# A change to a kernel

A Trainium2 kernel in Tile. Each change is traced through the code before it is run; then its result is given, and at the end why.

## The inputs

From the reference program:

~~~python
D_MODEL = 1024
BATCH = 1
SEQ = 256
DEPTH = 2
CTX_LEN = 256
GRID_W = 64
DA_HEADS = 6
DA_DIM = 32
DA_VDIM = 2 * DA_DIM
MLA_HEADS = 6
MLA_NOPE = 64
MLA_ROPE = 32
MLA_VDIM = 64
MLA_Q_RANK = 256
MLA_KV_RANK = 128
RET_HEADS = 4
RET_DIM = 64
RET_CHUNK = 128
DA_WIDTH = DA_HEADS * DA_VDIM
MLA_WIDTH = MLA_HEADS * MLA_VDIM
RET_WIDTH = RET_HEADS * RET_DIM
MIX_WIDTH = DA_WIDTH + MLA_WIDTH + RET_WIDTH
IN_SPLIT_SIZES = (DA_HEADS * 2 * DA_DIM, DA_HEADS * 2 * DA_DIM, DA_HEADS * DA_VDIM,
                  MLA_Q_RANK, MLA_KV_RANK, MLA_ROPE,
                  RET_WIDTH, RET_WIDTH, RET_WIDTH, RET_WIDTH)
IN_COLS = sum(IN_SPLIT_SIZES)
ATTN_ROT_DIM = 32
ROPE_BASE = 10000.0
Q_BLOCK = 128
N_EXPERTS = 16
N_GROUPS = 4
EXPERTS_PER_GROUP = N_EXPERTS // N_GROUPS
TOPK_GROUP = 1
TOP_K = 2
D_EXPERT = 512
ROUTED_SCALE = 1.0
N_MOD = 6
ALPHA = (2 * DEPTH) ** 0.25
BETA = (8 * DEPTH) ** -0.25
LN_EPS = 1e-5
RMS_EPS = 1e-6
~~~

The reference program's inputs, by name, type and shape:

~~~text
x: float32 [1, 256, 1024]
c: float32 [1, 1024]
ctx: float32 [1, 256, 1024]
c_ctx: float32 [1024]
w_ada: float32 [2, 1024, 6144]
b_ada: float32 [2, 6144]
w_in: float32 [2, 1024, 2592]
da_lambda: float32 [2, 4, 32]
da_subln: float32 [2, 64]
mla_q_norm: float32 [2, 256]
mla_w_uq: float32 [2, 256, 576]
mla_kv_norm: float32 [2, 128]
mla_w_ukv: float32 [2, 128, 768]
ret_decay_f: float32 [2, 4]
ret_decay_b: float32 [2, 4]
w_out: float32 [2, 1024, 1024]
ln1_g: float32 [2, 1024]
ln1_b: float32 [2, 1024]
router_w: float32 [1024, 16]
router_b: float32 [16]
exp_w1: float32 [2, 16, 1024, 512]
exp_w3: float32 [2, 16, 1024, 512]
exp_w2: float32 [2, 16, 512, 1024]
ln2_g: float32 [2, 1024]
ln2_b: float32 [2, 1024]
~~~

## The kernel

This version passes the check below. Parts that the changes do not touch are left out, as marked.

~~~python
import math
from contextlib import ExitStack
import numpy as np
import concourse.bass as bass
import concourse.tile as tile
from concourse import mybir
F32 = mybir.dt.float32
F32R = mybir.dt.float32r
BF = mybir.dt.bfloat16
I32 = mybir.dt.int32
AF = mybir.ActivationFunctionType
ALU = mybir.AluOpType
AX = mybir.AxisListType
# ... lines 14 to 17 left out
LN_EPS = 1e-5
# ... lines 19 to 21 left out
BIG = 8192.0
# ... lines 23 to 89 left out
    slots = np.array([s for plan in PLANS for s in sum(plan, [])])
# ... lines 91 to 95 left out
class Stream:
# ... lines 97 to 100 left out
        self.tiles = {}
# ... lines 102 to 104 left out
    def add_ring(self, pool, bufs, tag, limit, halves=False, most=None):
        self.rings.append({"pool": pool, "free": bufs, "bufs": bufs, "tag": tag, "limit": limit, "halves": halves})
        self.pump(most)
    def drop_ring(self):
        r = self.rings.pop()
        assert r["free"] == r["bufs"], (r["free"], r["bufs"])
# ... lines 111 to 137 left out
    def take(self):
# ... lines 139 to 159 left out
def build(tc, x_in, ctx_in, wada, win, wout, wexp, wqkv, rw, prm_in, bro_in, lnr, cst_in, out, dbg=None):
# ... lines 161 to 163 left out
    V, A = Engine(nc.vector, load, "V"), Engine(nc.scalar, load, "A")
    G, T, S = nc.gpsimd, nc.tensor, nc.sync
# ... lines 166 to 179 left out
        for _, w in CHUNKS:
# ... lines 181 to 195 left out
    def want_exp(l):
        def part(t, lo, hi):
            ss = slots_of(l, t)
# ... lines 199 to 230 left out
    ws = Stream(nc, aps, widths)
    ws.known = marks["known", 0]
    cp = es.enter_context(tc.tile_pool(name="cp", bufs=1))
    ring = es.enter_context(tc.tile_pool(name="ring", bufs=1))
    hlp = es.enter_context(tc.tile_pool(name="hlp", bufs=4))
# ... lines 236 to 245 left out
    def C(name):
        o, n = CST[name]
        return cst[:, o:o + n]
# ... lines 249 to 254 left out
    ident = C("ident")
    eps_l = cp.tile([128, 1], F32, name="eps_l")
# ... lines 257 to 259 left out
    mean_of = cp.tile([128, 1], F32, name="mean_of")
    V.memset(mean_of, 1.0 / 1024)
    tab = cp.tile([128, 1], F32, name="tab")
# ... lines 263 to 265 left out
    def copy(out, in_, eng=None):
        if eng is None:
            n = int(np.prod(out.shape[1:]))
            eng = "A" if load["A"] + n / 1.2 + 170 < load["V"] + n / 0.96 + 70 else "V"
        if eng == "A":
            A.copy(out, in_)
        else:
            V.tensor_copy(out, in_)
    def level():
        load["A"] = load["V"] = 0.0
    def acc():
        return ps.tile([128, 512], F32, tag="acc", name="acc", bufs=2)
    def tpb():
        return ps.tile([128, 512], F32, tag="tp", name="tp", bufs=2)
    def sbig():
        return ps.tile([128, 1024], F32, tag="s", name="s", bufs=2)
# ... lines 282 to 288 left out
        T.matmul(o, lhsT=lh, rhs=rh, start=start, stop=False, skip_group_check=True)
        T.matmul(o, lhsT=lh, rhs=rl, start=False, stop=False, skip_group_check=True)
        T.matmul(o, lhsT=ll, rhs=rh, start=False, stop=stop, skip_group_check=True)
# ... lines 292 to 312 left out
        A.activation(t1, t1, AF.Exp, scale=-1.0)
        V.tensor_scalar_add(t2, t1, 1.0)
        A.activation(t3, t2, AF.Ln)
        V.tensor_scalar(ueq, t2, 1.0, None, op0=ALU.is_equal)
# ... lines 317 to 374 left out
        tp = tpb()
# ... lines 376 to 394 left out
        nc.scalar.dma_start(dst, bass.AP(tensor=src.tensor, offset=src.offset, ap=[[0, 128], [1, 1024]]))
    def spread(dst, src, q0, scale=1.0):
# ... lines 397 to 408 left out
    def lnrow(dst, which, l, queue=None):
        src = lnr[which, l]
        (queue or nc.scalar).dma_start(dst, bass.AP(tensor=src.tensor, offset=src.offset, ap=[[0, 128], [1, 1024]]))
    class Norm:
        def __init__(self, pool, n, bufs=2):
            self.st = pool.tile([128, n, 2, 6], F32, tag="bst", name="bst", bufs=bufs)
            self.mv = pool.tile([128, n, 2], F32, tag="bmv", name="bmv", bufs=bufs)
# ... lines 416 to 419 left out
        def finish(self, shift):
            mv, rs = self.mv, self.rs
# ... lines 422 to 446 left out
            h = p.tile([128, 8, w], F32R, tag="A", name=nm + "H")
# ... lines 448 to 478 left out
    def attention(l, mx, at, hH, hL, mix):
        last = l == DEPTH - 1
        NT = 2 if last else 4
        W = NT * 128
        tiles = range(NT)
# ... lines 484 to 523 left out
        ss = at.tile([128, 2, 4], F32, name="ss")
# ... lines 525 to 556 left out
        kT = mx.tile([96, 6, 512], F32, tag="A", name="kT")
# ... lines 558 to 632 left out
        sums = at.tile([128, NT, 16], F32, name="sums")
# ... lines 634 to 636 left out
        def mean_square(b):
            sq = at.tile([128, 512], F32, tag="w5", name="sq", bufs=3)
# ... lines 639 to 684 left out
                KK = [hlp.tile([128, 2, 512], F32R, tag="wh", name="KK") for _ in range(2)]
                QF = [hlp.tile([128, 2, 512], F32R, tag="wl", name="QF") for _ in range(2)]
# ... lines 687 to 755 left out
        dx = hlp.tile([128, 2, 512], F32, tag="wh", name="dx")
# ... lines 757 to 766 left out
        for d_, (lp, lgx, tab, pc) in enumerate(((lpf, lgf, "cp1", "rp"), (lpb, lgb, "cm", "p"))):
# ... lines 768 to 774 left out
        for dst, src, c0 in ((rkT, zkv, 0), (rqT, zqg, 0), (gT, zqg, 256)):
# ... lines 776 to 801 left out
        stt = hlp.tile([128, 1024], F32, tag="wl", name="ST")
# ... lines 803 to 888 left out
    def second_norm(l):
        xT, x2 = x1t["T"][:, 0], x1t["t"]
        for k in range(8):
            V.tensor_scalar(xT[:, k], xT[:, k], gains("ln2g", l)[:, k:k + 1], gains("ln2b", l)[:, k:k + 1], op0=ALU.mult,
                            op1=ALU.add)
        for i in range(2):
            for n in range(2):
                tp = tpb()
                for k in range(4):
                    T.transpose(tp[:, 128 * k:128 * k + 128], xT[:, 4 * n + k, 128 * i:128 * i + 128], ident)
                copy(x2[:, i, 512 * n:512 * n + 512], tp)
    mixer = Mix(0)
    at_stack = ExitStack()
    at = at_stack.enter_context(tc.tile_pool(name="at0", bufs=1, side="right"))
    xs = []
    for i in range(4):
        t = at.tile([128, 1024], F32, tag="P" if i < 3 else "AT", name="xs", bufs=3 if i < 3 else 2)
        nc.scalar.dma_start(t, (x_in if i < 2 else ctx_in)[128 * (i % 2):128 * (i % 2) + 128, :])
        xs.append(t)
# ... lines 908 to 915 left out
    for l in range(DEPTH):
        last = l == DEPTH - 1
        NT = 2 if last else 4
        W = NT * 128
        tiles = range(NT)
        ns = 1 if last else 2
        if l:
            at_stack = ExitStack()
            at = at_stack.enter_context(tc.tile_pool(name=f"at{l}", bufs=1, side="right"))
# ... lines 925 to 929 left out
        def wout_half(pool, tags):
            for half in range(2):
                raw = ws.take()
                for q in range(2):
                    pieces.append(split(raw[:, 1024 * q:1024 * q + 1024], 1024, pool, tags))
                ws.done()
        wout_half(None, ("wh", "wl"))
        by_time = (0, 1, 2, 6, 7, 3, 4, 5)
        for b in by_time:
            copy(mH[:, b, :], mix[:, b, :])
# ... lines 940 to 946 left out
        lnp = lns.enter_context(tc.tile_pool(name=f"lnp{l}", bufs=1))
# ... lines 948 to 954 left out
        wo = wos.enter_context(tc.tile_pool(name=f"wo{l}", bufs=4, side="right"))
        wout_half(wo, ("oh", "ol"))
        rowt = []
        for s in range(ns):
            for a in range(3):
                t = lnp.tile([128, 1024], F32, name=f"row{a}{s}")
                row(t, l, a, s)
                rowt.append(t)
        rws = lnp.tile([128, ns, 8, 32], F32, name="rws")
        csum = lnp.tile([128, ns, 32], F32, name="csum")
        tp = tpb()
        for s in range(ns):
            for a in range(2):
                G.tensor_tensor(rws[:, s, :, 16 * a:16 * a + 16], rwt, rt_of[l][:, 1 + a, s].unsqueeze(2).to_broadcast([128, 8, 16]),
                                op=ALU.mult)
            for k in range(8):
                T.matmul(tp[:, 32 * s:32 * s + 32], lhsT=one.to_broadcast([128, 128]), rhs=rws[:, s, k],
                         start=(k == 0), stop=(k == 7), skip_group_check=True)
        V.tensor_copy(csum.rearrange("p s c -> p (s c)"), tp[:, :32 * ns])
        lgt = acc()
        lgs = lnp.tile([128, NT, 16], F32, name="lgs")
        rbs = ExitStack()
        for i in tiles:
            st = i // 2
            m2r, gpr, bpr = rowt[3 * st:3 * st + 3]
# ... lines 980 to 982 left out
            xT = lnp.tile([128, 8, 128], F32, tag="xT", name="xT", bufs=2)
            halves = [slice(512 * n, 512 * n + 512) for n in range(2)]
            os_ = []
            for n in range(2):
                o = acc() if n else sbig()[:, 0:512]
                os_.append(o)
# ... lines 989 to 993 left out
            if i == NT - 1:
# ... lines 995 to 1003 left out
                ws.rings[0]["limit"] = marks[l]
                ws.add_ring(ringb, RB[l][0], "w", marks[l], most=None if last else 2)
                if last:
                    ws.add_ring(hlp, 4, ("wh", "wl"), marks[l], True)
            for n, c in enumerate(halves):
                tn = lnp.tile([128, 512], F32, tag="tn", name="tn", bufs=3)
                V.tensor_mul(tn, os_[n], m2r[:, c])
                V.scalar_tensor_tensor(xn[:, c], xn[:, c], ALPHA, tn, op0=ALU.mult, op1=ALU.add)
                tp = tpb()
                for k in range(4):
                    T.transpose(tp[:, 128 * k:128 * k + 128], xn[:, 512 * n + 128 * k:512 * n + 128 * k + 128], ident)
                A.copy(xT[:, 4 * n:4 * n + 4, :], tp.rearrange("p (k t) -> p k t", t=128))
                for k in range(4 * n, 4 * n + 4):
                    T.matmul(lgt[:, 16 * i:16 * i + 16], lhsT=xT[:, k, :], rhs=rws[:, st, k, 0:16], start=(k == 0),
                             stop=(k == 7), skip_group_check=True)
                nrm.half(0, n, xn[:, c])
            mean, rs, shift = nrm.finish(True)[0]
            lg_ = lgs[:, i]
            V.scalar_tensor_tensor(lg_, csum[:, st, 0:16], mean, lgt[:, 16 * i:16 * i + 16], op0=ALU.mult, op1=ALU.subtract)
            V.tensor_scalar(lg_, lg_, rs, -1.0, op0=ALU.mult, op1=ALU.mult)
            V.tensor_tensor(lg_, lg_, csum[:, st, 16:32], op=ALU.add)
            if i == NT - 1:
                A.activation(tab, rs, AF.Sigmoid)
            A.activation(xn, xn, AF.Identity, bias=shift, scale=rs)
            for c, eng in zip(halves, (V, G)):
                eng.tensor_tensor(h2[:, c], xn[:, c], gpr[:, c], op=ALU.mult)
                eng.tensor_tensor(h2[:, c], h2[:, c], bpr[:, c], op=ALU.add)
            if not last:
                nc.scalar.dma_start(h2d[128 * i:128 * i + 128, :], h2)
                if i == NT - 1:
                    ws.pump(after=h2[:, 1023:1024])
        rp_ = rbs.enter_context(tc.tile_pool(name=f"rt{l}", bufs=1, side="right"))
        def small(name, shape, dt=F32):
            return rp_.tile([128] + shape, dt, name=name)
        scr = small("scr", [NT, 16])
        A.activation(scr, lgs, AF.Sigmoid)
        if not last:
            xT = x1t["T"]
            ab = lnp.tile([128, 2, 8], F32, name="ab")
            for a, g in enumerate(("ln1g", "ln1b")):
                V.tensor_scalar_mul(ab[:, a], gains(g, l), ALPHA)
            for k in range(8):
                tp = tpb() if k % 2 else sbig()[:, 0:512]
                for i in tiles:
                    T.transpose(tp[:, 128 * i:128 * i + 128], x1[:, i, 128 * k:128 * k + 128], ident)
                A.activation(xT[:, :, k], tp.rearrange("p (s t) -> p s t", s=2), AF.Identity, bias=ab[:, 1, k:k + 1],
                             scale=ab[:, 0, k:k + 1])
        lns.close()
        ring2 = hps.enter_context(tc.tile_pool(name=f"ringc{l}", bufs=1))
        ws.add_ring(ring2, RB[l][1], "w", marks[l], most=None if last else 0)
        cho = small("cho", [NT, 16])
        V.tensor_tensor(cho, scr, B("rb")[:, None, :].to_broadcast([128, NT, 16]), op=ALU.add)
# ... lines 1056 to 1066 left out
        V.tensor_tensor(g2, g2, g3, op=ALU.max)
# ... lines 1068 to 1070 left out
        def first_max(v, desc, n, outm):
            V.reduce_max(r1, v, axis=AX.X)
            V.tensor_tensor(outm, v, r1.unsqueeze(2).to_broadcast([128, NT, n]), op=ALU.is_equal)
            V.tensor_tensor(outm, outm, desc[:, None, :].to_broadcast([128, NT, n]), op=ALU.mult)
            V.reduce_max(r1, outm, axis=AX.X)
            V.tensor_tensor(outm, outm, r1.unsqueeze(2).to_broadcast([128, NT, n]), op=ALU.is_equal)
        gm = small("gm", [NT, 4])
        first_max(gsv, C("gdesc"), 4, gm)
        cm = small("cm", [NT, 16])
        cmv = cm.rearrange("p i (g e) -> p (i g) e", e=4)
        gb = gm.rearrange("p i g -> p (i g)").unsqueeze(2).to_broadcast([128, NT * 4, 4])
        V.tensor_tensor(cmv, cho.rearrange("p i (g e) -> p (i g) e", e=4), gb, op=ALU.mult)
        gneg = small("gneg", [NT * 4])
        V.tensor_scalar(gneg, gm.rearrange("p i g -> p (i g)"), 1e30, -1e30, op0=ALU.mult, op1=ALU.add)
        V.tensor_tensor(cmv, cmv, gneg.unsqueeze(2).to_broadcast([128, NT * 4, 4]), op=ALU.add)
        o1 = small("o1", [NT, 16])
        o2 = small("o2", [NT, 16])
        first_max(cm, C("edesc"), 16, o1)
        V.scalar_tensor_tensor(cm, o1, -2e30, cm, op0=ALU.mult, op1=ALU.add)
        first_max(cm, C("edesc"), 16, o2)
# ... lines 1091 to 1094 left out
        pp = acc()
        for i in tiles:
            T.matmul(pp[:, 16 * i:16 * i + 16], lhsT=tri_b, rhs=seb[:, i, :], start=True, stop=(i == 0),
                     skip_group_check=True)
            for j in range(i):
                T.matmul(pp[:, 16 * i:16 * i + 16], lhsT=ones_b, rhs=seb[:, j, :], start=False, stop=(j == i - 1),
                         skip_group_check=True)
        for j in tiles:
            T.matmul(pp[:, 16 * NT:16 * NT + 16], lhsT=ones_b, rhs=seb[:, j, :], start=(j == 0), stop=(j == NT - 1))
        per_expert = small("pos1", [NT, 16])
        V.scalar_tensor_tensor(per_expert, pp[:, :16 * NT].rearrange("p (i e) -> p i e", e=16), 1.0, se, op0=ALU.add,
                               op1=ALU.mult)
        def CL(name):
            return C(name)[:, 16 * l:16 * l + 16]
        def on_tiles(pos, p):
            n = pos.shape[2]
            def bc(name):
                return CL(name)[:, None, 0:n].to_broadcast([128, NT, n])
# ... lines 1113 to 1115 left out
            V.scalar_tensor_tensor(pos, p, -1.0, t, op0=ALU.add, op1=ALU.add)
# ... lines 1117 to 1119 left out
        V.scalar_tensor_tensor(key, pp[:, 16 * NT:16 * NT + 16], 16.0, C("keya"), op0=ALU.mult, op1=ALU.add)
# ... lines 1121 to 1124 left out
        V.tensor_tensor(s256, key.unsqueeze(1).to_broadcast(bc3), key.unsqueeze(2).to_broadcast(bc3), op=ALU.is_gt)
        V.reduce_sum(rank, s256, axis=AX.X)
        V.tensor_tensor(slot_of, rank.unsqueeze(1).to_broadcast(bc3), CL("srank").unsqueeze(2).to_broadcast(bc3),
                        op=ALU.is_equal)
        def by_slot(dst, src):
            V.tensor_tensor(s256, slot_of, src.unsqueeze(1).to_broadcast(bc3), op=ALU.mult)
            V.reduce_sum(dst, s256, axis=AX.X)
        eid = small("eid", [16])
        eidi = small("eidi", [16], I32)
        by_slot(eid, C("eidx"))
        V.tensor_copy(eidi, eid)
        _, regs = nc.values_load_multi_w_load_instructions(
            eidi[0:1, 0:16], engines=[mybir.EngineType.SP], min_val=0, max_val=NE - 1,
            skip_runtime_bounds_check_because="the numbers of the sixteen experts")
        slot_expert.update({(l, s): r for s, r in enumerate(regs)})
        ws.known = marks[l]
        if last:
            ws.pump()
        pos1 = small("pos1s", [NT, 16])
        posm = small("posm", [NT, 16])
        for i in tiles:
            by_slot(pos1[:, i], per_expert[:, i])
        on_tiles(posm, pos1)
        exs = ExitStack()
        ex = exs.enter_context(tc.tile_pool(name=f"ex{l}", bufs=1))
        NM = 2 if last else 3
        VX = small("VX", [NM, 16])
        gt = small("gt", [NT, 16])
        def gates_of():
            V.tensor_mul(gt, scr, se)
            den = small("den", [NT])
            V.reduce_sum(den, gt, axis=AX.X)
            V.reciprocal(den, den)
            V.tensor_tensor(gt, gt, den.unsqueeze(2).to_broadcast([128, NT, 16]), op=ALU.mult)
        def tiles_beyond():
            nxf = small("nxf", [1])
            V.reduce_sum(nxf, VX.rearrange("p m e -> p (m e)"), axis=AX.X)
            nxi = small("nxi", [1], I32)
            V.tensor_copy(nxi, nxf)
            return nc.values_load(nxi[0:1, 0:1], min_val=0, max_val=16 * NM,
                                  skip_runtime_bounds_check_because="at most so many tiles for each expert")
        def next_beyond():
            wx = small("xw", [NM, 16])
            V.tensor_tensor(wx, VX, C("xdesc")[:, :16 * NM].rearrange("p (m e) -> p m e", e=16), op=ALU.mult)
            xr = small("xr", [1])
            wxf = wx.rearrange("p m e -> p (m e)")
            V.reduce_max(xr, wxf, axis=AX.X)
            V.tensor_scalar(wxf, wxf, xr, None, op0=ALU.is_equal)
            V.tensor_sub(VX, VX, wx)
            eo = small("eo", [16])
            V.reduce_sum(eo, wx.rearrange("p m e -> p e m"), axis=AX.X)
            xs_ = small("xs", [16])
            xb = small("xb", [1])
            V.reduce_sum(xs_[:, :NM], wx, axis=AX.X)
            V.tensor_mul(xs_[:, :NM], xs_[:, :NM], C("iota")[:, 1:NM + 1])
            V.reduce_sum(xb, xs_[:, :NM], axis=AX.X)
            V.tensor_scalar_mul(xb, xb, 128.0)
            ei = small("ei", [1], I32)
            V.tensor_mul(xs_, eo, eid)
            ef = small("ef", [1])
            V.reduce_sum(ef, xs_, axis=AX.X)
            V.tensor_copy(ei, ef)
            t16 = small("t16", [NT, 16])
            pj = small("pj", [NT])
# ... lines 1189 to 1197 stand in the diff
            V.tensor_scalar(t, C("iota"), pj[:, i:i + 1], None, op0=ALU.is_equal)
            return t
        def beyond_products(xo, ei, yy, halves_of_tile):
            e_reg = nc.values_load(ei[0:1, 0:1], engines=[mybir.EngineType.SP], min_val=0, max_val=NE - 1,
                                   skip_runtime_bounds_check_because="the number of one of the sixteen experts")
            hh = sbig()
            uo = ex.tile([128, 512], F32, tag="u", name="uo", bufs=2)
            for c in range(6):
                wt = halves_of_tile()
                for k in range(2):
                    S.dma_start(wt[k], wexp[l, bass.ds(e_reg, 1), c, :, 1024 * k:1024 * k + 1024].rearrange("a p f -> (a p) f"))
                if c < 4:
                    for k in range(4):
                        kk = 4 * (c % 2) + k
                        T.matmul(hh[:, 512 * (c // 2):512 * (c // 2) + 512], lhsT=xo[kk // 4][:, kk % 4, :],
                                 rhs=wt[k // 2][:, 512 * (k % 2):512 * (k % 2) + 512], start=(kk == 0), stop=(kk == 7))
                if c == 3:
                    A.activation(uo, hh[:, 0:512], AF.Sigmoid)
                    V.tensor_mul(uo, uo, hh[:, 0:512])
                    V.tensor_mul(uo, uo, hh[:, 512:1024])
                    tp = tpb()
                    for k in range(4):
                        T.transpose(tp[:, 128 * k:128 * k + 128], uo[:, 128 * k:128 * k + 128], ident)
                    V.tensor_copy(xo[0], tp.rearrange("p (k t) -> p k t", t=128))
                if c >= 4:
                    for k in range(2):
                        kk = 2 * (c - 4) + k
                        for n in range(2):
                            T.matmul(yy[:, 512 * n:512 * n + 512], lhsT=xo[0][:, kk, :],
                                     rhs=wt[k][:, 512 * n:512 * n + 512], start=(kk == 0),
                                     stop=(kk == 3), skip_group_check=True)
        halves = [slice(512 * n, 512 * n + 512) for n in range(2)]
        plan = PLANS[l]
        NX = len(plan)
        Os, OTs, gms, xs_of, us, ys_of = {}, {}, {}, {}, {}, {}
        only_pe = {mybir.EngineType.PE}
# ... lines 1234 to 1237 left out
        def ones_at(t):
            Os[t] = []
            for i in tiles:
                O = rp_.tile([128, 128], F32, tag="O", name="O", bufs=2 * NT)
                for n, s in enumerate(slots_of(l, t)):
                    pos = (pos0 if s < 2 else posm)[:, i, s:s + 1]
                    if n == 0:
                        V.tensor_scalar(O, C("iota"), pos, None, op0=ALU.is_equal)
                    else:
                        V.scalar_tensor_tensor(O, C("iota"), pos, O, op0=ALU.is_equal, op1=ALU.add)
                Os[t].append(O)
        def sums_at(o, O, of):
            for i in tiles:
                T.matmul(o, lhsT=O[i], rhs=of(i), start=(i == 0), stop=(i == NT - 1), skip_group_check=True)
# ... lines 1252 to 1261 stand in the diff
            for i in tiles:
                T.transpose(tp[:, 128 * i:128 * i + 128], O[i], ident)
            copy(dst, tp[:, 0:W])
        def mm6(ops, start, stop, order):
            same = ops[0][0] is ops[1][0]
            for j, ps_ in enumerate(order):
                for n, (o, lh, ll, rh, rl) in enumerate(ops):
                    T.matmul(o, lhsT=ll if ps_ == 2 else lh, rhs=rl if ps_ == 1 else rh,
                             start=start and j == 0 and not (same and n), stop=stop and j == 2 and not (same and not n),
                             skip_group_check=True)
        PF = 512
        def wsplit(raw):
            h = hlp.tile([128, 1024], F32R, tag="wh", name="wh")
            lo = hlp.tile([128, 1024], F32R, tag="wl", name="wl")
            A.copy(h, raw)
            c = 1024 - PF
            V.tensor_tensor(lo[:, :c], raw[:, :c], h[:, :c].bitcast(F32), op=ALU.subtract)
            G.tensor_tensor(lo[:, c:], raw[:, c:], h[:, c:].bitcast(F32), op=ALU.subtract)
            return h, lo
        def up(t, between):
            o = sbig()
            x = xs_of.pop(t)
            for c in range(4):
                if len(plan[t]) == 1:
                    xH, xL = x
                    raw = ws.take()
# ... lines 1288 to 1293 left out
                    ws.done()
                else:
                    for c2 in range(2):
                        raw = ws.take()
                        for q in range(2):
                            kk = 4 * (c % 2) + 2 * c2 + q
                            for r0, r1, e in groups(t):
                                T.matmul(o[r0:r1, halves[c // 2]], lhsT=x[:, kk, r0:r1], rhs=raw[e][:, halves[q]],
                                         start=(kk == 0), stop=(kk == 7), skip_group_check=True)
                        ws.done()
                for s in between[c]:
                    s()
            u = ex.tile([128, 512], F32, tag="u", name="u", bufs=2)
# ... lines 1307 to 1309 left out
            us[t] = u
        def hidden(t):
            u = us[t]
            tp = tpb()
            for k in range(4):
                T.transpose(tp[:, 128 * k:128 * k + 128], u[:, 128 * k:128 * k + 128], ident)
            uH = ex.tile([128, 4, 128], F32R, tag="uH", name="uH", bufs=2)
            d = uH.rearrange("p k t -> p (k t)")
            if len(plan[t]) == 1:
                uL = ex.tile([128, 4, 128], F32R, tag="uL", name="uL", bufs=2)
                A.copy(d, tp)
                V.tensor_sub(uL.rearrange("p k t -> p (k t)"), tp, d.bitcast(F32))
                us[t] = uH, uL
            else:
                copy(d.bitcast(F32), tp)
                us[t] = uH[:].bitcast(F32)
        def down(t, between=((),) * 4, final=None):
            o = sbig()
            u = us.pop(t)
            if len(plan[t]) == 1:
                uH, uL = u
                for kk in range(4):
                    if kk % 2 == 0:
                        raw = ws.take()
                    h, lo = wsplit(raw[:, 1024 * (kk % 2):1024 * (kk % 2) + 1024])
                    mm6([(o[:, halves[n]], uH[:, kk, :], uL[:, kk, :], h[:, halves[n]], lo[:, halves[n]])
                         for n in range(2)], kk == 0, kk == 3, (0, 1, 2))
                    if kk % 2:
                        ws.done()
                    for s in between[kk]:
                        s()
            else:
                for kk in range(4):
                    raw = ws.take()
                    for n in range(2):
                        for r0, r1, e in groups(t):
                            T.matmul(o[r0:r1, halves[n]], lhsT=u[:, kk, r0:r1], rhs=raw[e][:, halves[n]],
                                     start=(kk == 0), stop=(kk == 3), skip_group_check=True)
                    ws.done()
                    for s in between[kk]:
                        s()
            ys_of[t] = []
            for n in range(2):
                yH = ex.tile([128, 512], F32R, tag="yH", name="yH", bufs=2)
                yL = ex.tile([128, 512], F32R, tag="yL", name="yL", bufs=2)
                src = o[:, halves[n]]
                if final is not None:
                    ym = ex.tile([128, 512], F32, tag="u", name="ym", bufs=2)
                    V.tensor_mul(ym, src, final[:, halves[n]])
                    src = ym
                A.copy(yH, src)
                V.tensor_sub(yL, src, yH.bitcast(F32))
                ys_of[t].append((yH, yL))
        def from_ring():
            t = ringb.tile([128, 2048], F32, tag="w", name="wo", bufs=RB[l][0])
# ... lines 1365 to 1375 stand in the diff
            V.tensor_tensor(end, end, cnt, op=ALU.add)
            for m in range(NM):
                V.tensor_scalar(VX[:, m, :], end, 128.0 * (m + 1), None, op0=ALU.is_gt)
        if last:
            at_slots()
            f = x1t["f"]
            G.memset(f, 0.0)
            gains1 = ex.tile([16, 128], F32, name="gains1")
            for n in range(2):
                nc.scalar.dma_start(gains1[8 * n:8 * n + 8], lnr[n, l].rearrange("(k c) -> k c", c=128))
            def first_gain(which, op):
                lr = ex.tile([128, 1024], F32, name="lr")
                spread(lr, gains1, 8 * which, ALPHA)
                for i in tiles:
                    G.tensor_tensor(x1[:, i, :], x1[:, i, :], lr, op=op)
            def pick(dst, O):
                for k2 in range(2):
                    tp = tpb()
                    for kk in range(4):
                        k = 4 * k2 + kk
                        for i in tiles:
                            T.matmul(tp[:, 128 * kk:128 * kk + 128], lhsT=h2a[:, i, 128 * k:128 * k + 128], rhs=O[i],
                                     start=(i == 0), stop=(i == NT - 1), skip_group_check=True)
                    copy(dst[:, 4 * k2:4 * k2 + 4, :].rearrange("p k t -> p (k t)"), tp)
            def dispatch(j):
                xs_of[j] = ex.tile([128, 8, 128], F32, tag="x", name="x", bufs=2)
                pick(xs_of[j], Os[j])
            def to_tokens(j):
                O = Os.pop(j)
                OTs[j] = rp_.tile([128, W], F32R, tag="OT", name="OT", bufs=3)
                transposed_ones(OTs[j], O)
                gms[j] = rp_.tile([128, 1], F32, tag="gp", name="gp", bufs=2)
                gates_at(j, O, acc())(gms[j])
            def combine(j, n, dst):
                yH, yL = ys_of[j][n]
                for i in tiles:
                    oc = acc()
                    OT = OTs[j][:, 128 * i:128 * i + 128]
                    T.matmul(oc, lhsT=OT, rhs=yH, start=True, stop=False, skip_group_check=True)
                    T.matmul(oc, lhsT=OT, rhs=yL, start=False, stop=True, skip_group_check=True)
                    d = dst(i)[:, halves[n]]
                    V.tensor_add(d, d, oc)
            def combines(j):
                return [lambda n=n: combine(j, n, lambda i: f[:, i]) for n in range(2)]
            ones_at(0)
            dispatch(0)
            with tc.manual_schedule(engines=only_pe):
# ... lines 1423 to 1426 left out
                down(0)
            level()
            m5r = ex.tile([128, 1024], F32, name="m5r")
            spread(m5r, rows_of[l], 48)
            with tc.manual_schedule(engines=only_pe):
                for j in range(1, NX):
# ... lines 1433 to 1435 left out
                    if j != 2:
                        steps[2] = combines(0 if j == 1 else j - 2)
                    if j + 1 < NX:
                        ones_at(j + 1)
                    up(j, steps)
                    if j in (2, 4):
                        first_gain(j // 2 - 1, (ALU.mult, ALU.add)[j // 2 - 1])
                    if j + 1 < NX:
                        dispatch(j + 1)
                    if j > 1:
                        down(j - 1)
                hidden(NX - 1)
                first, second = combines(NX - 2)
                def so_far():
                    for i in tiles:
                        for c in halves:
                            G.tensor_tensor(f[:, i, c], f[:, i, c], m5r[:, c], op=ALU.mult)
                            G.tensor_tensor(x1[:, i, c], x1[:, i, c], f[:, i, c], op=ALU.add)
                down(NX - 1, [[first], [second, so_far], [], []], m5r)
                for n in range(2):
                    combine(NX - 1, n, lambda i: x1[:, i])
            rows2 = ring2.tile([128, 2048], F32, tag="w", name="rows2", bufs=RB[l][1])
            g2r, b2r = rows2[:, 0:1024], rows2[:, 1024:2048]
            lnrow(g2r, 2, l, S)
            lnrow(b2r, 3, l, S)
            for _ in range(3):
                ws.drop_ring()
            with tc.For_i(0, tiles_beyond(), 1):
                ei, pj, gj = next_beyond()
                gp = acc()
# ... lines 1466 to 1472 stand in the diff
                V.tensor_copy(ot, gp[:, 0:W])
                xo = ex.tile([128, 8, 128], F32, name="xo", tag="x", bufs=2)
                pick(xo, O)
                yy = sbig()
                beyond_products((xo[:, 0:4], xo[:, 4:8]), ei, yy, from_ring)
                for n in range(2):
                    yo = ex.tile([128, 512], F32, tag="yH", name="yo", bufs=2)
                    V.scalar_tensor_tensor(yo, yy[:, halves[n]], gpl, m5r[:, halves[n]], op0=ALU.mult, op1=ALU.mult)
                    for i in tiles:
                        oc = acc()
                        T.matmul(oc, lhsT=ot[:, 128 * i:128 * i + 128], rhs=yo, start=True, stop=True)
                        V.tensor_add(x1[:, i, halves[n]], x1[:, i, halves[n]], oc)
            for i in tiles:
                nrm = Norm(ex, 1)
                for c in halves:
                    nrm.half(0, c.start // 512, x1[:, i, c])
                mean, rs, shift = nrm.finish(False)[0]
                for c in halves:
                    r = x1[:, i, c]
                    V.scalar_tensor_tensor(r, r, mean, g2r[:, c], op0=ALU.subtract, op1=ALU.mult)
                    V.scalar_tensor_tensor(r, r, rs, b2r[:, c], op0=ALU.mult, op1=ALU.add)
# ... lines 1494 to 1503 stand in the diff
            for t in xg:
                A.activation(t.rearrange("p (a b) -> p a b", b=128), ident.unsqueeze(1).to_broadcast([128, 8, 128]),
# ... lines 1506 to 1520 stand in the diff
            def to_tokens(t):
                OTs[t] = rp_.tile([128, W], F32R, tag="OT", name="OT", bufs=NXG + 3)
                transposed_ones(OTs[t], Os.pop(t))
            def place(dst, x, ll=None):
                for g in range(2):
                    tp = tpb()
                    for k in range(4):
                        T.transpose(tp[:, 128 * k:128 * k + 128], x[:, 512 * g + 128 * k:512 * g + 128 * k + 128], ident)
                    d = dst[:, 4 * g:4 * g + 4, :].rearrange("p k t -> p (k t)")
                    A.copy(d, tp)
                    if ll is not None:
                        V.tensor_sub(ll[:, 4 * g:4 * g + 4, :].rearrange("p k t -> p (k t)"), tp, d.bitcast(F32))
            def tokens(t):
                xH = ex.tile([128, 8, 128], F32R, tag="xH", name="xH")
                if len(plan[t]) == 1:
                    xL = ex.tile([128, 8, 128], F32R, tag="xL", name="xL")
                    place(xH, xg[t % NXG], xL)
                    xs_of[t] = xH, xL
                else:
                    xs_of[t] = xH[:].bitcast(F32)
                    place(xs_of[t], xg[t % NXG])
            def add_to_stream(k, oc):
                for s in range(2):
                    V.scalar_tensor_tensor(xT[:, s, k], oc[:, 256 * s:256 * s + 256], modT[l][:, 5, k, s:s + 1],
                                           xT[:, s, k], op0=ALU.mult, op1=ALU.add)
            def combine(t, k):
                c = slice(128 * (k % 4), 128 * (k % 4) + 128)
                oc = acc()
# ... lines 1549 to 1554 stand in the diff
            with tc.manual_schedule(engines=only_pe):
                for t in range(2):
                    ones_at(t)
                    lists(t)
                ws.pump(after=gms[1])
                for t in range(2):
                    to_tokens(t)
                at_slots()
                ones_at(2)
                lists(2)
                to_tokens(2)
                tokens(0)
                for t in range(NX):
                    steps = combines(t - 2) if t > 1 else [[] for _ in range(4)]
                    if t:
                        steps[0].insert(0, lambda t=t: hidden(t - 1))
                    if t + NXG < NX:
                        ones_at(t + NXG)
                    up(t, steps)
                    if t + 1 < NX:
                        tokens(t + 1)
                    more = [[], [lambda t=t: lists(t + NXG)], [], [lambda t=t: to_tokens(t + NXG)]]
                    if t + NXG >= NX:
                        more = [[]] * 4
                    if t:
                        down(t - 1, more)
                    else:
# ... lines 1582 to 1640 stand in the diff
            for s in range(2):
# ... lines 1642 to 1649 stand in the diff
                        A.activation(hf[:, kk], x[:, kk], AF.Identity, bias=hsc[:, 1, k, s:s + 1], scale=hsc[:, 0, k, s:s + 1])
                    A.copy(hH[:, 2 * g:2 * g + 2, c], hf)
                    for kk in range(2):
                        k = 2 * g + kk
                        (G if kk else V).tensor_tensor(low(hL, k)[:, 0, c], hf[:, kk], hH[:, k, c].bitcast(F32),
                                                       op=ALU.subtract)
        exs.close()
        hps.close()
    es.close()
_IN = ["x_in", "ctx_in", "wada", "win", "wout", "wexp", "wqkv", "rw", "prm", "bro", "lnr", "cst"]
def layout(i):
    a = {k: np.asarray(v) for k, v in i.items()}
# ... lines 1662 to 1667 left out
    for l in range(2):
        w = a["w_in"][l]
        p = []
        for name, n in CHUNKS:
            m = np.concatenate([w[:, lo:hi] for lo, hi in CHUNK_COLS[name]], axis=1)
            p.append(m.reshape(2, 4, 128, n).transpose(0, 2, 1, 3).reshape(-1))
        parts.append(np.concatenate(p))
# ... lines 1675 to 1679 left out
    r["wexp"] = np.concatenate([e1, e3, e2], axis=2)
    wq = a["mla_w_uq"].reshape(2, 2, 128, 576).transpose(0, 2, 1, 3).reshape(2, 128, 1152)
    wkv = a["mla_w_ukv"].reshape(2, 128, 6, 2, 64).transpose(0, 1, 3, 2, 4).reshape(2, 128, 768)
    r["wqkv"] = np.concatenate([wq, wkv], axis=2)
# ... lines 1684 to 1686 left out
    dec = np.stack([a["ret_decay_f"], a["ret_decay_b"]], axis=1)
    lgp = np.repeat(dec.reshape(8, 2), 64, axis=1).T
    r["prm"] = c(np.concatenate([
        cols(a["c"], 8), cols(a["c_ctx"], 8), np.concatenate([a["da_subln"].T] * 2, axis=0),
        cols(a["mla_q_norm"], 4), cols(a["mla_kv_norm"], 2), lgp, cols(a["ln1_g"], 16), cols(a["ln1_b"], 16),
        cols(a["ln2_g"], 16), cols(a["ln2_b"], 16), cols(a["b_ada"], 96)], axis=1))
# ... lines 1693 to 1696 left out
def kernel(**inputs):
# ... lines 1698 to 1701 left out
    args = [nc.dram_tensor(f"in_{n}_dram", arrays[n].shape, F32, kind="ExternalInput").ap() for n in _IN]
    args.append(nc.dram_tensor("out_0_dram", (256, 1024), F32, kind="ExternalOutput").ap())
# ... lines 1704 to 1707 left out
~~~

## The check

Each version is built for the chip and then run in the instruction-level simulator with its race detector on. The run must end, and the outputs must be finite and agree with the reference within bounds. A version can fail by a data race, a semaphore race, a deadlock, NaN or inf, wrong values, a read of memory that it has not written, or a refusal by the build. The simulator fills memory that was never written with NaN and refuses most reads of bytes that still belong to an earlier tile. Tile gives a tile its slot at its first write; tiles of one tag take their slots in the order in which the code first writes them, while other ready work may be reordered; a deadlock over slots is found when the kernel is built.

## Change 1, to the kernel above

~~~diff
--- before.py
+++ after.py
@@ -1189,9 +1189,10 @@
             V.tensor_tensor(t16, posm, eo[:, None, :].to_broadcast([128, NT, 16]), op=ALU.mult)
             V.reduce_sum(pj, t16, axis=AX.X)
             V.tensor_scalar(pj, pj, xb, None, op0=ALU.subtract)
-            V.tensor_tensor(t16, gts, eo[:, None, :].to_broadcast([128, NT, 16]), op=ALU.mult)
-            gj = small("gj", [NT])
-            V.reduce_sum(gj, t16, axis=AX.X)
+            V.tensor_tensor(t16, gts[:, :, :, 0], eo[:, None, :].to_broadcast([128, NT, 16]), op=ALU.mult)
+            gj = small("gj", [NT, 2])
+            V.reduce_sum(gj[:, :, 0], t16, axis=AX.X)
+            V.tensor_copy(gj[:, :, 1], gts[:, :, 0, 1])
             return ei, pj, gj
         def ones_beyond(i, pj):
             t = rp_.tile([128, 128], F32, tag="Ob", name="Ob", bufs=2)
@@ -1252,10 +1253,10 @@
         def gates_at(t, O, o):
             ss = slots_of(l, t)
             w = len(ss)
-            sums_at(o[:, 0:w], O, lambda i: (gt if ss[0] < 2 else gts)[:, i, ss[0]:ss[0] + w])
+            sums_at(o[:, 0:2 * w], O, lambda i: (first_two if ss[0] < 2 else gts)[:, i, ss[0]:ss[0] + w])
             def take(dst):
                 for n, (_, p0, np_) in enumerate(plan[t]):
-                    V.tensor_copy(dst[p0:p0 + np_], o[p0:p0 + np_, n:n + 1])
+                    V.tensor_copy(dst[p0:p0 + np_], o[p0:p0 + np_, 2 * n:2 * n + 1])
             return take
         def transposed_ones(dst, O):
             tp = tpb()
@@ -1365,11 +1366,17 @@
             return t[:, 0:1024], t[:, 1024:2048]
         gates_of()
         cnt = small("cnt", [16])
-        gts = small("gts", [NT, 16])
+        first_two = small("first_two", [NT, 2, 2])
+        gts = small("gts", [NT, 16, 2])
+        for i in tiles:
+            for x in (first_two, gts):
+                G.tensor_scalar(x[:, i, :, 1], C("p").to_broadcast([128, x.shape[2]]), 1.0, 128.0 * i + 1.0, op0=ALU.mult,
+                                op1=ALU.add)
+        V.tensor_copy(first_two[:, :, :, 0], gt[:, :, 0:2])
         def at_slots():
             by_slot(cnt, pp[:, 16 * NT:16 * NT + 16])
             for i in tiles:
-                by_slot(gts[:, i], gt[:, i])
+                by_slot(gts[:, i, :, 0], gt[:, i])
             end = small("end", [16])
             V.tensor_tensor(end, cnt, CL("thr"), op=ALU.is_gt)
             V.tensor_tensor(end, end, CL("beyond"), op=ALU.mult)
@@ -1466,7 +1473,7 @@
                 O = [ones_beyond(i, pj) for i in tiles]
                 for i in tiles:
                     T.transpose(gp[:, 128 * i:128 * i + 128], O[i], ident)
-                sums_at(gp[:, 256:257], O, lambda i: gj[:, i:i + 1])
+                sums_at(gp[:, 256:258], O, lambda i: gj[:, i])
                 gpl = small("gpl", [1])
                 V.tensor_copy(gpl, gp[:, 256:257])
                 ot = ex.tile([128, 512], F32, tag="u", name="ot", bufs=2)[:, 0:W]
@@ -1494,10 +1501,6 @@
                     (S if i else nc.scalar).dma_start(out[128 * i:128 * i + 128, c], r)
             rbs.close()
         else:
-            info = small("info", [NT, 2])
-            for i in tiles:
-                G.tensor_scalar(info[:, i, 0:1], C("p"), 1.0, 128.0 * i, op0=ALU.mult, op1=ALU.add)
-                G.tensor_scalar(info[:, i, 1:2], C("p"), 0.0, 1.0, op0=ALU.mult, op1=ALU.add)
             tmpi = small("tmpi", [1])
             NXG = 3
             xg = [ex.tile([128, 1024], F32, name=f"xg{n}", tag=f"xg{n}") for n in range(NXG)]
@@ -1506,15 +1509,14 @@
                              AF.Copy, scale=0.0)
             def gather(x, ll):
                 gi = rp_.tile([128, 1], I32, tag="gi", name="gi", bufs=4)
-                V.tensor_scalar(tmpi, ll[:, 1:2], -BIG, BIG, op0=ALU.mult, op1=ALU.add)
-                V.tensor_add(gi, tmpi, ll[:, 0:1])
+                V.tensor_scalar(tmpi, ll[:, 1:2], 0.0, BIG, op0=ALU.is_equal, op1=ALU.mult)
+                V.scalar_tensor_tensor(gi, ll[:, 1:2], -1.0, tmpi, op0=ALU.add, op1=ALU.add)
                 G.indirect_dma_start(out=x, out_offset=None, in_=h2d[:, :],
                                      in_offset=bass.IndirectOffsetOnAxis(ap=gi, axis=0),
                                      bounds_check=W - 1, oob_is_err=False)
             def lists(t):
                 ll = acc()
-                sums_at(ll[:, 0:2], Os[t], lambda i: info[:, i, :])
-                take = gates_at(t, Os[t], ll[:, 2:4])
+                take = gates_at(t, Os[t], ll)
                 gather(xg[t % NXG], ll)
                 gms[t] = rp_.tile([128, 1], F32, tag="gp", name="gp", bufs=NXG + 2)
                 take(gms[t])
@@ -1549,6 +1551,10 @@
                 for n, y in enumerate(ys_of[t][k // 4]):
                     T.matmul(oc, lhsT=y[:, c], rhs=OTs[t], start=(n == 0), stop=(n == 1), skip_group_check=True)
                 add_to_stream(k, oc)
+            def tile2(tag, name):
+                return ex.tile([128, 2, 256], F32, tag=tag, name=name, bufs=2)
+            def from_hlp():
+                return [hlp.tile([128, 1024], F32R, tag=t, name="wo")[:].bitcast(F32) for t in ("wh", "wl")]
             def combines(t):
                 return [[lambda k=k: combine(t, k) for k in (2 * q, 2 * q + 1)] for q in range(4)]
             level()
@@ -1582,59 +1588,64 @@
                         for x in sum(more, []):
                             x()
                 hidden(NX - 1)
-                A.activation(tab, us[NX - 1][0][:, 0, 0:1].bitcast(F32), AF.Sqrt, bias=eps_l, scale=0.0)
-                down(NX - 1, combines(NX - 2))
-                for k in range(8):
-                    combine(NX - 1, k)
-            for _ in range(2):
-                ws.drop_ring()
             with tc.For_i(0, tiles_beyond(), 1):
                 ei, pj, gj = next_beyond()
                 O = [rp_.tile([128, 128], F32, tag="O", name="O", bufs=2 * NT) for _ in tiles]
                 for i in tiles:
                     V.tensor_scalar(O[i], C("iota"), pj[:, i:i + 1], None, op0=ALU.is_equal)
                 ll = acc()
-                sums_at(ll[:, 0:2], O, lambda i: info[:, i, :])
-                sums_at(ll[:, 2:3], O, lambda i: gj[:, i:i + 1])
+                sums_at(ll[:, 0:2], O, lambda i: gj[:, i])
                 gather(xg[0], ll)
                 gpl = small("gpl", [1])
-                V.tensor_copy(gpl, ll[:, 2:3])
+                V.tensor_copy(gpl, ll[:, 0:1])
                 ot = rp_.tile([128, W], F32R, tag="OT", name="ot", bufs=NXG + 3)[:].bitcast(F32)
                 transposed_ones(ot, O)
                 xo = ex.tile([128, 8, 128], F32R, tag="xH", name="xo")[:].bitcast(F32)
                 place(xo, xg[0])
                 yy = sbig()
-                beyond_products((xo[:, 0:4], xo[:, 4:8]), ei, yy, from_ring)
+                beyond_products((xo[:, 0:4], xo[:, 4:8]), ei, yy, from_hlp)
                 yo = ex.tile([128, 8, 128], F32R, tag="xL", name="yo")[:].bitcast(F32)
                 V.tensor_scalar_mul(yo, yy.rearrange("p (k c) -> p k c", c=128), gpl)
                 for k in range(8):
                     oc = acc()
                     T.matmul(oc, lhsT=yo[:, k], rhs=ot, start=True, stop=True)
                     add_to_stream(k, oc)
-            def tile2(tag, name):
-                return ex.tile([128, 2, 256], F32, tag=tag, name=name, bufs=2)
-            stats = []
-            for s in range(2):
-                mean, msq = acc()[:, 0:256], sbig()[:, 0:256]
-                sums = tile2("yL", "sums")[:, 0]
+            st = sbig()
+            with tc.manual_schedule(engines=only_pe):
+                down(NX - 1, combines(NX - 2))
                 for k in range(8):
-                    T.matmul(mean, lhsT=mean_of.to_broadcast([128, 128]), rhs=xT[:, s, k], start=(k == 0), stop=(k == 7),
-                             skip_group_check=True)
-                    sq = sums if k == 0 else tile2("uH", "sq")[:, 0]
-                    A.activation(sq, xT[:, s, k], AF.Square)
-                    if k:
-                        V.tensor_add(sums, sums, sq)
-                T.matmul(msq, lhsT=mean_of.to_broadcast([128, 128]), rhs=sums, start=True, stop=True)
-                mr = tile2("yH", "mr")
-                A.copy(mr[:, 0], mean)
-                A.activation(mr[:, 1], mean, AF.Square)
-                V.tensor_tensor(mr[:, 1], msq, mr[:, 1], op=ALU.subtract)
-                A.activation(mr[:, 1], mr[:, 1], AF.Sqrt, bias=eps_l)
-                V.reciprocal(mr[:, 1], mr[:, 1])
-                stats.append(mr)
+                    combine(NX - 1, k)
+                    last_sq = tile2("uL" if k % 2 else "uH", "sq").rearrange("p s t -> p (s t)")
+                    A.activation(last_sq, xT[:, :, k], AF.Square)
+                    for n, x in enumerate((xT[:, :, k], last_sq.rearrange("p (s t) -> p s t", s=2))):
+                        for i in tiles:
+                            T.matmul(st[:, 8 * k + 2 * i + n:8 * k + 2 * i + n + 1], lhsT=x[:, i // 2, 128 * (i % 2):128 * (i % 2) + 128],
+                                     rhs=mean_of, start=True, stop=True, skip_group_check=True)
+            for _ in range(2):
+                ws.drop_ring()
             ws.rings[0]["limit"] = 10 ** 9
             ws.known = marks["known", 1]
             ws.pump()
+            A.activation(tab, last_sq[:, 0:1], AF.Sqrt, bias=eps_l, scale=0.0)
+            mv = small("mv", [4, 2])
+            ab_ = small("ab_", [2, 4])
+            V.reduce_sum(mv.rearrange("p i a -> p (i a)"), st[:, 0:64].rearrange("p (k j) -> p j k", j=8), axis=AX.X)
+            V.tensor_tensor(ab_[:, 0], mv[:, :, 0], mv[:, :, 0], op=ALU.mult)
+            V.scalar_tensor_tensor(ab_[:, 0], mv[:, :, 1], LN_EPS, ab_[:, 0], op0=ALU.add, op1=ALU.subtract)
+            V.reciprocal(ab_[:, 0], ab_[:, 0])
+            A.activation(ab_[:, 0], ab_[:, 0], AF.Sqrt)
+            V.scalar_tensor_tensor(ab_[:, 1], mv[:, :, 0], -1.0, ab_[:, 0], op0=ALU.mult, op1=ALU.mult)
+            stats = []
+            for s in range(2):
+                tp = tpb()
+                for a in range(2):
+                    for i in range(2):
+                        c = 256 * a + 128 * i
+                        T.matmul(tp[:, c:c + 128], lhsT=ab_[:, a, 2 * s + i:2 * s + i + 1].to_broadcast([128, 128]), rhs=ident,
+                                 start=True, stop=True, skip_group_check=True)
+                r = tile2("yH", "r")
+                A.copy(r.rearrange("p a t -> p (a t)"), tp)
+                stats.append(r)
             rbs.close()
             mixer = Mix(l + 1)
             hH, hL = mixer.pair("h", 512)
@@ -1642,8 +1653,8 @@
                 c = slice(256 * s, 256 * s + 256)
                 for g in range(4):
                     x = xT[:, s, 2 * g:2 * g + 2]
-                    V.tensor_tensor(x, x, stats[s][:, 0:1].to_broadcast([128, 2, 256]), op=ALU.subtract)
-                    (G if g % 2 else V).tensor_tensor(x, x, stats[s][:, 1:2].to_broadcast([128, 2, 256]), op=ALU.mult)
+                    for a, op in ((0, ALU.mult), (1, ALU.add)):
+                        (G if g % 2 and a else V).tensor_tensor(x, x, stats[s][:, a:a + 1].to_broadcast([128, 2, 256]), op=op)
                     hf = tile2(("u", "uH", "uL")[g % 3], "hf")
                     for kk in range(2):
                         k = 2 * g + kk
~~~

### Trace

1. Hunks in order:
 - `next_beyond`: `gj` becomes `[128, NT, 2]` (gate, token number).
 - `gates_at`: the sum covers `2*w` columns, and `take` reads column `2n`.
 - `gts` becomes `[128, NT, 16, 2]`. `first_two` `[128, NT, 2, 2]` is new, with numbers written by `G`.
 - Last layer's loop: `gp[:, 256:258]`.
 - `info` is removed. `gather` takes a token number plus one. `lists` makes one sum.
 - `tile2` moves up; `from_hlp` is new, on tags `wh`/`wl`.
 - Layer 0's overflow loop moves ahead of `down(NX - 1)`. Norm statistics now come from single-column matmuls into `st`, through `mv` and `ab_`, and are spread into `r` (tag `yH`).
 - Final hunk: multiply then add replaces subtract then multiply.

2. Who writes `gts` and `first_two` before they are read? The number columns come from `G.tensor_scalar(x[:, i, :, 1], C("p").to_broadcast(...), 1.0, 128.0 * i + 1.0, ...)` for every `i`, widths 2 and 16, both in SBUF. Token p of tile i gets p + 128i + 1: 1..128 for i=0, 257..384 for i=2, 385..512 for i=3. `first_two[..., 0]` is copied from `gt` after `gates_of()`. `gts[..., 0]` is written in `at_slots()`. `lists(0)` and `lists(1)` precede that call in layer 0; if they read only `first_two`, nothing unwritten is touched. `ones_at` uses `pos0 if s < 2 else posm`, the same division as `first_two if ss[0] < 2`. `lists(2)` follows `at_slots()`. All columns have a writer.

3. Column meaning. With w=1, column 0 is the gate and column 1 the number. With w=2, columns are gate0, number, gate1, number. A row of a tile belongs to one position, so one token, and every slot carries the same number; column 1 is right for all rows. `take` reads gate n at `2 * n`. The rhs is `[128, w, 2]`, contiguous, against an output of `[128, 2w]`. Element counts agree; whether the builder wants equal ranks is not printed, and the Trainium skill does not say.

4. `gather`, by hand. Row with token 300: column 1 is 301, `tmpi` is 0, `gi` is 300. Empty row: column 1 is 0, `tmpi` = 8192, `gi` = 8191, above `W - 1` = 511, skipped under `oob_is_err=False`. `ll` in PSUM is the only PSUM tensor of the second instruction, `tmpi` being in SBUF; this meets the PSUM page's one-PSUM-input limit for VectorE. Skipped rows keep earlier finite data, `xg` being cleared by the `AF.Copy, scale=0.0` activation, and their gate is 0.

5. Last layer's loop: W=256, so transposes fill `gp` columns 0..255 and the sums take 256 and 257 of the same 512-column bank. The sums' start flag clears bits, not data; as the Trainium skill's PSUM page has it, bytes not written stay readable. `gpl` reads 256, the gate.

6. Moved loop, layer 0: which live tiles cross it? `us[NX-1]` (tags `uH`, `uL`), `ys_of[NX-2]` (`yH`, `yL`), two OT tiles and the last raw ring tiles. Loop allocations:
 - `O`: four of 8 slots; older one-hots are finished after `transposed_ones`.
 - `OT`: one of 6 slots.
 - `xH`, `xL`: one slot each; the last `tokens` pair was consumed by `up(NX - 1)`.
 - `u`: two slots; the last `u` was consumed by `hidden`.
 - `s`: `yy` and `hh` are exactly two, and `up`'s output is already read.
 None of these tags needs a slot held by a tile whose reader comes after the loop.

7. Was the ring drop needed before the loop? Formerly `from_ring` took tag `w` of `ringb`, so the ring had to be idle. Now each of six trips takes one `wh` and one `wl` of `hlp`, four slots each, F32R bitcast to F32, 1024 columns each. `add_ring(hlp, ...)` runs only under `if last`, so the stream does not own them in layer 0. Their matmul readers release them trip by trip. The two drops now follow the last `down`, when every taken tile has met `ws.done()`. Most of `Stream` itself is left out.

8. Order on PE: `down(NX - 1, combines(NX - 2))` finishes the NX-2 sums, then for each k: `combine`, the add into `xT[:, :, k]`, the square, eight matmuls. PE waits for V and A each time, but neither waits for a later PE instruction. `st` is first written after `down`'s `o`; two `s` slots hold both. `sq` alternates `uH` and `uL`, two slots each, and the hidden tiles are done after `down`. No cycle.

9. Do the eight matmuls address well? k=0, i=0 writes columns 0 and 1; k=3, i=2 writes 28 and 29; k=7, i=3 writes 62 and 63. All distinct, one bank, each `start=True, stop=True`; nothing accumulates, so clearing bits harms nothing. lhsT is `[128, 128]`, rhs `mean_of` `[128, 1]`. The result is tokens on partitions, with x/1024 and x²/1024 summed over 128 features.

10. One shape looks odd: `A.activation(last_sq, xT[:, :, k], AF.Square)` writes a `[128, 512]` view from a `[128, 2, 256]` view. Counts are equal, 512, and traversal order is s then t on both, so the values land where the later `(s t)` split reads them. A refusal would need a builder rule on equal ranks; none is printed. It remains a residual risk.

11. Statistics: `(k j) -> p j k` with j = 2i + n reduces over k into `mv[i, n]`, 8 values. Then (msq + 1e-5) − mean², reciprocal, square root gives 1/σ; `ab_[:, 1]` = −mean/σ. Every column of `st` 0..63 was written. `LN_EPS` is a module constant.

12. Spread: lhsT is column `2s + i` repeated, rhs is `ident`, so out[m, n] = ab[n] in every partition. Columns 256a + 128i cover 0..511 of `tp`, copied to `r` as `[128, 2, 256]`. Tag `yH` has two slots for two `r`; the `yH` tiles of NX-1 were last read by the final `combine`. Both `r` stay until the final hunk, which takes `u`, `uH`, `uL`, not `yH`.

13. The final hunk multiplies by `stats[s][:, 0:1]`, then adds `[:, 1:2]`: x/σ − mean/σ, the same normalisation. G takes the add on odd g, all in SBUF. `ab_` and `mv` lie in `rp_`, closed after `stats` is built. `mixer` comes after.

14. Weighing: no ordering, value or slot fault was found. The riskiest new accesses are `last_sq` with its unlike view and the overflow loop placed between live tiles; for the latter `beyond_products(..., from_hlp)` closes the ring question. A pass is expected, with some doubt over rank checks in the builder and over unseen `Stream` lines.

Verdict before the run: it passes the check (chance of passing: 73 in 100).

### Result

The version passed the check.

## Why change 1 passed

A near version deadlocked:

~~~text
DeadlockException: Deadlock detected!
Tile wh_7033 (needed by I-7035, InstTensorCopy from kernel.py::158) is waiting for a slot of tag 'wh' (without tag= or offset=, a tile's tag is its name) of pool 'hlp' (bufs=4); all of that tag's slots are held by wh_6950, wh_6954, wh_6960, wh_6964.
Tile w150_7041 (needed by I-7042, InstDMACopy from kernel.py::135) is waiting for a slot of tag 'w' of pool 'ring' (bufs=3); all of that tag's slots are held by w147_6845, w148_6958, w149_6968.
Tile sq_6725 (needed by I-6726, InstActivation from kernel.py::158) is waiting for a slot of tag 'yL' of pool 'ex0' (bufs=2); all of that tag's slots are held by yL_6713, yL_6717.
[cut]
~~~

From that version to this one:

~~~diff
--- before.py
+++ after.py
@@ -1616,10 +1616,10 @@
                 for k in range(8):
                     combine(NX - 1, k)
-                    last_sq = tile2("yL" if k < 4 else "uH", "sq").rearrange("p s t -> p (s t)")
+                    last_sq = tile2("uL" if k % 2 else "uH", "sq").rearrange("p s t -> p (s t)")
                     A.activation(last_sq, xT[:, :, k], AF.Square)
                     for n, x in enumerate((xT[:, :, k], last_sq.rearrange("p (s t) -> p s t", s=2))):
                         for i in tiles:
-                            T.matmul(st[:, 2 * i + n:2 * i + n + 1], lhsT=x[:, i // 2, 128 * (i % 2):128 * (i % 2) + 128],
-                                     rhs=mean_of, start=(k == 0), stop=(k == 7), skip_group_check=True)
+                            T.matmul(st[:, 8 * k + 2 * i + n:8 * k + 2 * i + n + 1], lhsT=x[:, i // 2, 128 * (i % 2):128 * (i % 2) + 128],
+                                     rhs=mean_of, start=True, stop=True, skip_group_check=True)
             for _ in range(2):
                 ws.drop_ring()
@@ -1630,5 +1630,5 @@
             mv = small("mv", [4, 2])
             ab_ = small("ab_", [2, 4])
-            V.tensor_copy(mv, st[:, 0:8].rearrange("p (i a) -> p i a", a=2))
+            V.reduce_sum(mv.rearrange("p i a -> p (i a)"), st[:, 0:64].rearrange("p (k j) -> p j k", j=8), axis=AX.X)
             V.tensor_tensor(ab_[:, 0], mv[:, :, 0], mv[:, :, 0], op=ALU.mult)
             V.scalar_tensor_tensor(ab_[:, 0], mv[:, :, 1], LN_EPS, ab_[:, 0], op0=ALU.add, op1=ALU.subtract)
~~~

The tightest place is the chain over `k` after `down(NX - 1, ...)`, which PE runs in written order under `tc.manual_schedule(engines=only_pe)`. The line that keeps it right is `tile2("uL" if k % 2 else "uH", "sq")`: by then `down` has finished with the `uH`/`uL` tiles, so both tags have slots to free.

The near version had `"yL" if k < 4 else "uH"`. Its message says `sq_6725` waits for tag `yL` (bufs=2), held by `yL_6713` and `yL_6717`; likely these are the two `yL` tiles of `down(NX - 1)`. `combine` reads `ys_of[t][k // 4]`, the first until k=3, the second until k=7. The k=0 square needs a slot, its matmuls precede `combine(NX - 1, 1)` on PE, and no slot frees before k=3: a cycle. The waits for `wh_7033` and `w150_7041` are likely consequences.

The deciding rule, slots held until the last reader, comes from code and message.

The near version had a second fault, not run: `start=(k == 0)` opened eight groups in one bank. By the skill page on PSUM each `first_mm` clears the bank's bits, so seven of eight columns would lose their k=0 term. `start=True, stop=True` on separate columns prevents that.

On a chip. No chip run of this version is shown, and a pass in the simulator leaves that open.

The trace in hindsight. The forecast was right. Step 8 decided it: `sq` on `uH` and `uL`, whose tiles end with `down`, so neither A nor V waits for a later PE instruction. Step 9 closed the other risk: columns 0, 1, 28, 29, 62 and 63 recount correctly, all 64 are distinct and nothing accumulates. Step 7 correctly kept `hlp` out of the stream in layer 0.



The pass settles the rank doubts of steps 3 and 10 and the `Stream` doubt of step 7, for this builder and simulator only. Step 2 rested on `slots_of`, the plans and the values of `C("p")`, all left out.

To carry over. When scratch tiles inside a PE-ordered loop share a tag with that loop's operands, check that a slot is freed before the scratch is first needed. When several columns of one PSUM bank accumulate across a loop, check that no later start flag clears an open group's bits.
